# A change to a kernel

A Trainium2 kernel in raw Bass. Each change is traced through the code before it is run; then its result is given, and at the end why.

## The inputs

From the reference program:

~~~python
D_MODEL = 1024
BATCH = 1
SEQ = 512
DEPTH = 1
GRID_W = 64
POOL_WINDOWS = (2, 4, 8, 16)
POOL_WIDTH = D_MODEL // 2
POOL_GROUP = POOL_WIDTH // len(POOL_WINDOWS)
ATTN_HEADS = 8
HEAD_DIM = (D_MODEL // 2) // ATTN_HEADS
ATTN_WIDTH = ATTN_HEADS * HEAD_DIM
MIX_WIDTH = POOL_WIDTH + ATTN_WIDTH
WIN_ROWS_MAX = 8
WIN_COLS = 16
N_EXPERTS = 16
EC_CAPACITY = 2
D_EXPERT = 2 * D_MODEL
PLE_DIM = 256
RMS_EPS = 1e-6
DEPTH_2 = 2
N_A_LAYERS = DEPTH_2 // 2
N_B_LAYERS = DEPTH_2 - N_A_LAYERS
EPS = 1e-6
CHUNK = 128
A_WIDTH = 2 * D_MODEL
A_GROUP_WIDTH = 256
A_GROUPS = A_WIDTH // A_GROUP_WIDTH
HEAD_DIM_2 = 128
DILATED_GROUPS = ((128, 1), (512, 4), (2048, 16))
N_GROUPS = len(DILATED_GROUPS)
Q_HEADS_PER_GROUP = D_MODEL // HEAD_DIM_2
KV_HEADS_PER_GROUP = 2
Q_PER_KV = Q_HEADS_PER_GROUP // KV_HEADS_PER_GROUP
N_Q_HEADS = N_GROUPS * Q_HEADS_PER_GROUP
N_KV_HEADS = N_GROUPS * KV_HEADS_PER_GROUP
B_WIDTH = Q_HEADS_PER_GROUP * HEAD_DIM_2
BAND = 128
def setup_inputs(seed=0):
    out = dict(first_inputs(seed))
    for name, value in second_inputs(seed + 1).items():
        if name != "x":
            out[name + "_2"] = value
    return out
def setup_inputs(seed=0):
    import zlib
    import numpy as np
    out = dict(_drawn_inputs(seed))
    spreads = {}
    factors = {'norm_mix': 4.053,
     'pool_scale': 4.054,
     'q_norm': 8.0,
     'k_norm': 8.0,
     'rpb': 5.334,
     'norm_ffn': 4.328,
     'norm_ple': 8.0,
     'norm_ple_post': 6.953,
     'a_ada_b_2': 8.0,
     'a_norm_g_2': 6.822,
     'a_sgu_g_2': 8.0,
     'a_b_spatial_2': 8.0,
     'kv_ada_b_2': 8.0,
     'kv_norm_g_2': 8.0,
     'k_norm_g_2': 8.0,
     'b_ada_b_2': 8.0,
     'b_norm_g_2': 8.0,
     'b_q_norm_g_2': 8.0}
    for name, (base, spread) in spreads.items():
        noise = np.random.default_rng([zlib.crc32(name.encode()), seed]).standard_normal(out[name].shape)
        drawn = base * np.exp(spread * noise) if base else spread * noise
        out[name] = __import__('jax').numpy.asarray(drawn.astype(out[name].dtype))
    for name, factor in factors.items():
        out[name] = (out[name] * factor).astype(out[name].dtype)
    return out
~~~

## The kernel

This version passes the check below. Parts that the changes do not touch are left out, as marked.

~~~python
from contextlib import ExitStack
import numpy as np
import concourse.bass as bass
from concourse import mybir
P = 128
D = 1024
KD = D // P
S = 512
NT = S // P
HD1, H1 = 64, 8
ROWS, COLS = 8, 64
WIN = 16
NE, CAP, F = 16, 64, 2048
# ... lines 14 to 17 left out
SLAB = 2048
SLAB_E = 2 * SLAB
SLABS_E = 12
RING_E = 9
TURN = 3
ADDS = 8 * NE
# ... lines 24 to 37 left out
def grid_constants():
    i = np.arange(P)
    ident = np.eye(P, dtype=np.float32)
# ... lines 41 to 51 left out
    early = np.concatenate([ident, blocks, jmod, stack], axis=1)
# ... lines 53 to 59 left out
    wins = np.concatenate([window(1, (0, 1, 2)), window(0, (0, 1)), window(3, (2, 3)), ident], axis=1)
# ... lines 61 to 69 left out
def bass_kernel(nc, a, out):
# ... lines 71 to 77 left out
    with ExitStack() as ctx:
# ... lines 79 to 82 left out
        RAW = [at(f"raw{i}", 16 + 8 * i, [P, SLAB]) for i in range(RING)]
        WHI = [at(f"w_hi{i}", 48 + 16 * i, [P, SLAB], F32R) for i in range(2)]
        WLO = [at(f"w_lo{i}", 56 + 16 * i, [P, SLAB], F32R) for i in range(2)]
# ... lines 86 to 89 left out
        E_PLACES = (172, 206.84375, 32, 16, 48, 112, 64, 140, 96)
        WE = [at(f"w_expert{i}", kb, [P, SLAB_E]) for i, kb in enumerate(E_PLACES)]
# ... lines 92 to 109 left out
        XE = at("chosen", 128, [P, KD // 2, P])
        XG = at("gathered_rows", 130, [P, 512])
        HT = at("hidden_t", 188, [P, KD, P])
        GSIL = at("gate_silu", 197, [P, D])
        HR = at("hidden_rows", 197, [P, D])
# ... lines 115 to 123 left out
        PROJ_HI = at("w_proj_hi", 96, [P, SLAB], F32R)
        PROJ_LO = at("w_proj_lo", 104, [P, SLAB], F32R)
        PTOK = at("p_tok", 104, [P, NT, 256])
        WORK = [at(f"topk_work{i}", 132 + 2 * i, [NE, S]) for i in range(2)]
        MASK = at("topk_mask", 136, [NE, S])
        TIES = at("rank_ties", 128, [P, S])
        ABOVE = at("rank_above", 132, [P, SLAB])
        WR = at("w_router_sb", 194.5, [P, KD, P // 4])
        FOLD = at("router_fold", 195.5, [P, NE])
        AFF = at("affinity", 192.5, [P, NT, NE + 1])
        POS = at("position", 193, [P, NT, NE + 1])
# ... lines 135 to 156 left out
        CE = at("const_early", 201, [P, 3 * P + CAP])
# ... lines 158 to 162 left out
        ident, blocks64, jmod = CE[:, 0:P], CE[:, P:2 * P], CE[:, 2 * P:3 * P]
# ... lines 164 to 194 left out
        stream, n_of, before = [], {"W": [], "A": []}, {}
# ... lines 196 to 212 left out
        def tm_slabs(w, k0=0, cols=2, c0=0):
            return [[slab("W", tm_src(w, k0 + 4 * s, c0 + 512 * h)) for s in range(2)] for h in range(cols)]
# ... lines 215 to 262 left out
        def note_norm(k):
# ... lines 264 to 266 left out
            for kc in range(KD):
                if k == 0 and kc == 6:
                    note(("cols",), "dve")
# ... lines 270 to 306 left out
        for h in range(2):
            for t in range(NT):
                note(("wout", h, t), "dve")
                for u in ((), (0,), (1,), (2, 3))[t] if h else ():
                    note(("turn", u, 0), "act")
                    note(("turn", u, 1), "dve")
# ... lines 313 to 405 left out
                note(("q2ss", 0, 0), "act", 2)
            for key in ends_in(u - 1) if u else []:
                if key[0] == "q2":
                    note(("q2ss",) + key[1:], "act", 2)
            if u == 18:
                note(("nm_t",), "dve", 2)
            if u == 19:
                note(("l_t",), "dve", 2)
            if u == 20:
                note(("dilated",), "dve", 2)
            if u:
                note(("t", u - 1), "act", 5)
            for key in ends_in(u):
                note_chunk(key)
            if u:
                note(("o", u - 1), "o", 6 + (u - 1) % 2)
        note_chunk(("z", 4))
        note(("w_t",), "dve", 2)
        note(("w_d",), "dve", 5)
        note_chunk(("z", 5))
        Z_STEPS = (3, 3, 3, 3, 2, 2, 0, 0)
        for h in range(H2):
            note(("comb", h), "dve", 3 + h % 2)
            count["lo"] += 1
            if h == 2:
                note_chunk(("z", 6))
            if h == 5:
                note_chunk(("z", 7))
        ring[0] = 5
        for h in range(2):
            for t in range(NT):
                note(("bo", h, t), "dve")
        def bank(key):
            return PS[fills[key][3]]
        def fill_no(key):
            return fills[key][0] + 1
        PS = [ctx.enter_context(nc.psum_tensor(f"bank{i}", [P, 512], F32)) for i in range(8)]
        def sem(name):
# ... lines 444 to 449 stand in the diff
        f_hi, f_lo = sem("split_hi"), sem("split_lo")
        freed = {"act": sem("bank_read_by_act"), "dve": sem("bank_read_by_dve"), "lo": f_lo,
                 "head": sem("head_scaled"), "o": sem("outputs_copied")}
        ada_fold = sem("ada_folded")
        s_const, s_rows, s_x = sem("consts_loaded"), sem("rows_loaded"), [sem(f"x_loaded{t}") for t in range(NT)]
        s_wins, s_ga, s_wp, s_cnt = sem("windows_loaded"), sem("gate_a_bias"), sem("w_pool_loaded"), sem("counts_loaded")
        s_rpb, s_pad, s_bias = sem("rpb_loaded"), sem("rpb_zeroed"), sem("bias_loaded")
        s_init, s_cols, s_csil, s_cexp = sem("dve_init"), sem("cols_ready"), sem("c_silu"), sem("c_exp")
        n_sq, n_ms, n_sqrt, n_rstd, n_xn, n_xa = (sem(x) for x in ("norm_sq", "norm_ms", "norm_sqrt", "norm_rstd", "norm_x", "norm_x_act"))
        h_sq, h_rec = sem("head_sq"), sem("head_rec")
        p_step = sem("pool_step")
        a_nm, a_exp, a_rr, a_nrm = sem("neg_max"), sem("exp_done"), sem("row_rec"), sem("probabilities")
        s_grow, s_late, s_wr, s_p, s_wz = sem("gain_row"), sem("late_loaded"), sem("router_loaded"), sem("p_loaded"), sem("router_padded")
        r_used, k_step, k_exp = sem("router_step"), sem("topk_step"), sem("router_exp")
        s_xr, s_shift = sem("rows_rooted"), sem("logits_shifted")
        x_upd = sem("x_updated")
        s_store = sem("stored")
        m_x, m_xt, m_s, m_h, m_c = (sem(x) for x in ("e_gathered", "e_chosen_turned", "e_sel_turned", "e_hidden_turned", "e_combined"))
        v_silu, v_xg, v_xe, v_st, v_ht, v_y = (sem(x) for x in ("e_silu", "e_rows", "e_chosen", "e_sel_t", "e_hidden_t", "e_y"))
        d_selg, d_sel, d_cur, d_hid, d_add = (sem(x) for x in ("e_selg", "e_sel", "e_cur", "e_hidden", "e_added"))
        g_small, s_ws, s_bs, s_gb = sem("gmlp_step"), sem("w_spatial_loaded"), [sem("b_spatial0"), sem("b_spatial1")], sem("gate_b_bias")
        c_step, c_exp = sem("merge_step"), sem("merge_exp")
        c_mid, d_own, d_dil = sem("merge_sum"), sem("own_rows_weighed"), sem("dilated_rows_weighed")
        kv_full, b_full = sem("kv_norm_scaled"), sem("b_norm_scaled")
        used_by, halves = {}, [0]
        def tm_used(ws, key):
            halves[0] += 1
            used_by[ws[0]] = (half_used, halves[0])
            used_by[ws[1]] = (filled, fill_no(key))
        for i, w in W_IN.items():
            used_by[w] = (filled, fill_no(("in", 2 * i + 1)))
        tm_used(W_V[0], ("v", 3))
        for h in range(2):
            tm_used(W_OUT[h], ("wout", h, 3))
        used_by[W_PROJ] = (filled, fill_no(("proj", 1, 3)))
        for h in range(2):
            tm_used(W_PGATE[h], ("pgate", h, 3))
        for h in range(4):
# ... lines 488 to 511 left out
        def down_slab(i):
            return 2 * (i % 2) + i // 2
        def e_last(kb):
            last = NE * SLABS_E - 1
            return last - (last - E_PLACES.index(kb)) % RING_E + 1
# ... lines 517 to 531 left out
        n_half, n_half_ms = sem("norm_first_half"), sem("norm_first_half_ms")
# ... lines 533 to 563 left out
        LGX = at("logits_x", 193.5, [P, NT, NE])
# ... lines 565 to 567 left out
        M8 = FSM[0:NE, 32:40]
        RANK_GE, RANK_GT, RANK_EQ, RANK = FSM[:, 40:44], FSM[:, 44:48], FSM[:, 48:52], FSM[:, 52:56]
        k_rank, k_rank_sum = sem("rank_counted"), sem("rank_summed")
        ONEROW = bass.AP(ONES.ap().tensor, ONES.ap().offset, [[ONES.ap().ap[0][0], NE], [0, S]])
        V_NORMED = 7
        e_sq, v_sq, g_act, x_mul, s_ada, g_mul = sem("e_sq"), sem("v_sq"), sem("gmlp_act"), sem("x_mul"), sem("ada_scaled"), sem("gated_values")
# ... lines 574 to 586 left out
        def _(sp):
# ... lines 588 to 603 left out
                sp.dma_start(raw3(n, src.shape[1]), src).then_inc(loaded[slot(n)], 16)
            wg, wu = (a[x][0].rearrange("e (s p k) f -> e s p (k f)", p=P, k=2) for x in ("w_gate", "w_up"))
            wd = a["w_down"][0].rearrange("e (s p k) d -> e s p (k d)", p=P, k=4)
            def load_expert(e, i, place):
                src = (wg, wu)[i // 4][e, i % 4] if i < 8 else wd[e, down_slab(i - 8)]
                sp.dma_start(WE[place][:, :], src).then_inc(e_loaded[place], 16)
            for n in range(1, N_E - 1):
                load(n)
                if n == 4:
                    sp.dma_start(CW[:, :], c_wins).then_inc(s_wins, 16)
                if n == 10:
                    load_expert(0, 1, 1)
            sp.wait_ge(filled, fill_no(("ot1", 3)))
            sp.dma_start(PTOK[:, :, :], a["p"][0, 0].rearrange("(t p) d -> p t d", p=P)).then_inc(s_p, 16)
            sp.dma_start(CL[:, :], c_late).then_inc(s_late, 16)
            sp.dma_start(QGS, c_steep).then_inc(s_late, 16)
            sp.wait_ge(filled, fill_no(("pool", 3)))
            sp.dma_start(GROW[:, :], bc(a["norm_ffn"], 0, D)).then_inc(s_grow, 16)
            sp.wait_ge(s_wz, 1)
            sp.dma_start(WR[:, :, 0:NE], a["w_router"][0].rearrange("(k p) e -> p k e", p=P)).then_inc(s_wr, 16)
            load(N_E - 1)
            for g in range(RING_E):
                if g == 1:
                    continue
                if g == 2:
                    for n in (N_E - 3, N_E - 2):
                        _, kind, i = stream[n]
                        sp.wait_ge(lo_ready, i + 1) if kind == "W" else sp.wait_ge(ada_fold, fold_done(i))
                if g == 3:
                    _, kind, i = stream[N_E - 4]
                    sp.wait_ge(lo_ready, i + 1) if kind == "W" else sp.wait_ge(ada_fold, fold_done(i))
                    sp.wait_ge(lo_ready, W_PROJ + 1)
                if g == 4:
                    sp.wait_ge(*used_by[W_OUT[1][0]])
                if g == 5:
                    sp.wait_ge(filled, fill_no(("wout", 1, 3)))
                if g == 7:
                    sp.wait_ge(filled, fill_no(("logits",)))
# ... lines 642 to 653 stand in the diff
                _, kind, i = stream[n]
                if n < N_E + RING:
                    sp.wait_ge(e_used, e_last(16 + 16 * (slot(n) // 2)))
                if n == N_E + RING:
                    sp.wait_ge(e_used, e_last(140))
                    sp.dma_start(GROW_E[:, :], bc(a["norm_ple_post"], 0, D)).then_inc(s_grow, 16)
                if kind == "W" and i == W_AV[0][0]:
                    sp.wait_ge(d_add, ADDS)
                    sp.dma_start(WS_IN[:, :, :], a["a_w_spatial_2"][0].rearrange("g t s -> t g s")).then_inc(s_ws, 16)
                    sp.dma_start(GATE_A[:, :], bc(a["a_ada_b_2"], 2 * D, D)).then_inc(s_ga, 16)
                    sp.dma_start(GATE_B[:, :], bc(a["b_ada_b_2"], 2 * D, D)).then_inc(s_gb, 16)
                if kind == "W" and i in W_AU:
                    g = W_AU.index(i)
                    if g >= 2:
                        sp.wait_ge(freed["dve"], fills[("am", g - 2, 1)][2])
                    sp.dma_start(BS[g % 2][:, :], bc(a["a_b_spatial_2"], g * P, P)).then_inc(s_bs[g % 2], 16)
                load(n)
            rows_out = out[0].rearrange("(t p) d -> p t d", p=P)
            sp.wait_ge(x_upd, 28)
            sp.dma_start(rows_out[:, :, 0:512], X[:, :, 0:512]).then_inc(s_store, 16)
            for t in range(NT):
                sp.wait_ge(x_upd, 29 + t)
                sp.dma_start(rows_out[:, t, 512:D], X[:, t, 512:D]).then_inc(s_store, 16)
            sp.wait_ge(s_store, 16 * (NT + 1))
        @block.gpsimd
        def _(pool):
            nc.gpsimd.memset(RPB[:, :, :], 0.0).then_inc(s_pad, 1)
            pool.wait_ge(s_pad, 1)
            pool.dma_start(RPB[:, :, WIN:WIN + 31], a["rpb"][0]).then_inc(s_rpb, 16)
            pool.wait_ge(s_rpb, 16)
            for r in range(ROWS):
                pool.dma_start(bass.AP(rpb_wide.tensor, r * H1 * ROWS * 63, [[ROWS * 63, H1], [1, ROWS * 63]]),
                               RPB[:, r:r + ROWS, :].rearrange("h k j -> h (k j)")).then_inc(s_rpb, 16)
            pool.dma_start(rpb_wide[ROWS * H1 * ROWS * 63:].rearrange("(a b) -> a b", a=1), RPB[0:1, 0, 0:16]).then_inc(s_rpb, 16)
            pool.wait_ge(s_rpb, 16 * (ROWS + 2))
            pool.wait_ge(filled, fill_no(("in", 4)))
            for half in range(2):
                pool.dma_start(BIAS[half * 64:(half + 1) * 64, :, :].rearrange("p k j -> p (k j)"),
# ... lines 692 to 735 left out
        def _(pe):
# ... lines 737 to 748 left out
            def keep_busy(key, n):
                before_ = fills[key][4]
                pe.wait_ge(freed[fills[before_][1]], fills[before_][2])
                for _ in range(n):
                    nc.tensor.transpose(bank(key)[:, 0:P], ident, ident)
            def norm_by_tiles(k):
                banks = {}
                def turn(chunks, t):
                    pe.wait_ge(*rows_scaled(k, t, chunks[0] // 4))
                    for kc in chunks:
                        if t == 0:
                            banks[kc] = begin(("norm", k, kc))
                        last = nc.tensor.transpose(banks[kc][:, t * P:(t + 1) * P], XNORM[k][:, t, kc * P:(kc + 1) * P], ident)
                        if t == NT - 1:
                            last.then_inc(filled, 1)
                for t in range(NT - 1):
                    for chunks in (range(0, 4), range(4, KD)):
                        turn(chunks, t)
                    if t:
                        keep_warm(banks[0], NT - 1, 10 if t == 1 else 4)
                for chunks in (range(0, 4), range(4, KD)):
                    turn(chunks, NT - 1)
            def keep_warm(b, t, n):
                for _ in range(n):
                    nc.tensor.transpose(b[:, t * P:(t + 1) * P], ident, ident)
            def norm(k):
                banks = []
                for chunks in (range(0, 4), range(4, KD)) if k in (3, 4) else (range(0, 6), range(6, KD)):
                    for t in range(NT):
                        pe.wait_ge(*rows_scaled(min(k, 4), t, chunks[0] // 4))
                        for kc in chunks:
                            if t == 0:
                                banks.append(begin(("norm", k, kc)))
                            last = nc.tensor.transpose(grid_tile(banks[kc], t) if k == 0 else banks[kc][:, t * P:(t + 1) * P],
                                                       XNORM[k][:, t, kc * P:(kc + 1) * P], ident)
                            if t == NT - 1:
                                last.then_inc(filled, 1)
                    if k == 0 and chunks[0] == 0:
                        pe.wait_ge(s_rows, 16 * (len(COL_ROWS) + 2))
                        b = begin(("cols",))
                        nc.tensor.transpose(b[:, 0:NCOL], ROWS_IN[0:NCOL, :], ident[0:NCOL, 0:NCOL]).then_inc(filled, 1)
# ... lines 790 to 792 left out
            def fm_chunk(w, c, key, ah, al, f0=None):
                hi, lo = slab_ready(w)
                b = begin(key)
                for kc in range(KD):
                    if f0 is not None:
                        pe.wait_ge(f_lo, f0 + kc + 1)
                    cols = slice(kc * 256 + c * P, kc * 256 + (c + 1) * P)
                    mm(b[:, :], hi[:, cols], ah[:, kc, :], start=(kc == 0), stop=False)
                    mm(b[:, :], hi[:, cols], al[:, kc, :], start=False, stop=False)
                    last = mm(b[:, :], lo[:, cols], ah[:, kc, :], start=False, stop=(kc == KD - 1))
                last.then_inc(filled, 1)
            def tm_unit(ws, keys, ah, al, f0=None, halves=(0, 1), between=None, ahead=None, by_chunks=False):
                banks = []
                for s in range(2):
# ... lines 807 to 821 left out
                    for t in range(NT):
# ... lines 823 to 827 left out
                        for k in range(4):
# ... lines 829 to 833 left out
                            first, final = s == 0 and k == 0, s == 1 and k == 3
                            mm(b[:, :], a_hi, hi[:, r], start=first, stop=False)
# ... lines 836 to 872 left out
            def first_chunks():
                w = W_IN[HEADS1[0] // 2]
                banks = {}
                def products(c, kc, weights, x, start=False, stop=False):
                    cols = slice(kc * 256 + c * P, kc * 256 + (c + 1) * P)
                    return mm(banks[c][:, :], weights[:, cols], x[:, kc, :], start=start, stop=stop)
# ... lines 879 to 904 left out
            def in_step(s):
# ... lines 906 to 908 left out
                cols = slice(kc * 256 + j % 2 * P, kc * 256 + (j % 2 + 1) * P)
                mm(b[:, :], hi[:, cols], AH[:, kc, :], start=(kc == 0), stop=False)
                mm(b[:, :], hi[:, cols], AL[:, kc, :], start=False, stop=False)
                last = mm(b[:, :], lo[:, cols], AH[:, kc, :], start=False, stop=(kc == KD - 1))
# ... lines 913 to 917 left out
            for i in range(N1 + 1):
# ... lines 919 to 933 left out
                for x in range(2):
                    if i:
# ... lines 936 to 938 left out
                        for k in range(len(kts)):
                            last = nc.tensor.transpose(b[:, k * P:(k + 1) * P], SP1[2 * ((i - 1) % 2) + x][:, k * P:(k + 1) * P],
                                                       ident)
# ... lines 942 to 963 left out
            def turn_rows(t):
                pe.wait_ge(*rows_scaled(1, t))
                for x in range(2):
                    b = begin(("turn", t, x))
                    for k in range(4):
                        last = nc.tensor.transpose(b[:, k * P:(k + 1) * P], XNORM[1][:, t, (4 * x + k) * P:(4 * x + k + 1) * P],
                                                   ident)
# ... lines 971 to 974 left out
            for h in range(2):
# ... lines 976 to 978 left out
                if h == 0:
                    pe.wait_ge(s_p, 16)
                    for c in range(2):
                        b = begin(("pt", c))
                        for t in range(NT):
                            last = nc.tensor.transpose(b[:, t * P:(t + 1) * P], PTOK[:, t, c * P:(c + 1) * P], ident)
# ... lines 985 to 987 left out
            for t in range(NT):
# ... lines 989 to 992 left out
                pe.wait_ge(freed["act"], fills[("turn", t, 0)][2])
                pe.wait_ge(freed["dve"], fills[("turn", t, 1)][2])
# ... lines 995 to 1002 left out
            def projected(h, t):
                b = begin(("proj", h, t))
                for k in range(2):
                    r = slice(k * D + h * 512, k * D + (h + 1) * 512)
                    p_h, p_l = PH[:, k, t * P:(t + 1) * P], PL[:, k, t * P:(t + 1) * P]
                    mm(b[:, :], p_h, hi[:, r], start=(k == 0), stop=False)
                    mm(b[:, :], p_h, lo[:, r], start=False, stop=False)
                    last = mm(b[:, :], p_l, hi[:, r], start=False, stop=(k == 1))
                last.then_inc(filled, 1)
            projected(0, 0)
            b = begin(("logits_t",))
            for t in range(NT):
                if t == 0:
                    pe.wait_ge(freed["act"], fills[("logits",)][2])
                last = mm(b[:, t * NE:(t + 1) * NE], LGT[:, t * P:(t + 1) * P], FOLD[:, :], start=True, stop=True)
            last.then_inc(filled, 1)
            projected(0, 1)
            pe.wait_ge(k_step, 5)
            b = begin(("aff_b",))
            for t in range(NT):
                last = nc.tensor.transpose(b[:, t * P:(t + 1) * P], column_of(AFF, t, 0, P), ident)
            last.then_inc(filled, 1)
            b = begin(("aff_t",))
            for t in range(NT):
                last = nc.tensor.transpose(b[0:NE, t * P:(t + 1) * P], AFF[:, t, 0:NE], ident)
            last.then_inc(filled, 1)
            for i in range(2, 2 * NT):
                projected(i // NT, i % NT)
            def turn_ranks():
                b = begin(("pos_t",))
                for i, (rows, n) in enumerate(((MASK, 1), (WORK[1], 2))):
                    pe.wait_ge(k_step, 5 + 16 + n)
                    for t in range(NT):
                        last = nc.tensor.transpose(b[:, (i * NT + t) * NE:(i * NT + t + 1) * NE], rows[:, t * P:(t + 1) * P],
                                                   ident[0:NE, 0:NE])
                last.then_inc(filled, 1)
            def gather():
                for t in range(NT):
                    for x in range(2):
# ... lines 1042 to 1051 stand in the diff
                    last = nc.tensor.transpose(PS[7][:, t * P:(t + 1) * P], SELG[:, t, :], ident)
                last.then_inc(m_s, 1)
            def turn_hidden(half):
                for j in range(4):
                    cols = HR[:, half * 512:(half + 1) * 512].rearrange("p (c k) -> p k c", k=4)[:, j, :]
                    last = nc.tensor.transpose(PS[half][:, j * P:(j + 1) * P], cols, ident)
                last.then_inc(m_h, 1)
            def expert_in(place, k, b0):
                for n in range(2):
                    for x in range(2):
                        c0 = k % 2 * F + x * D + n * 512
                        last = mm(PS[b0 + n][HALF[x], :], XE[:, k % 4, HALF[k // 4]], WE[place][:, c0:c0 + 512],
# ... lines 1064 to 1069 stand in the diff
                    for x in range(2):
                        c0 = k * D + x * 512
                        last = mm(PS[4][HALF[x], :], HT[:, 4 * q + k, HALF[half]], WE[place][:, c0:c0 + 512],
                                  start=(i == 0 and k == 0), stop=(i == 7 and k == 3), skip_group_check=True)
                if i % 2:
                    last.then_inc(e_used, 1)
            def combine(t, base_):
                if t:
                    pe.wait_ge(d_add, base_ + 2 * t)
                for x in range(2):
                    mm(PS[6 + x][:, :], SELT[HALF[x], t * P:(t + 1) * P], Y[HALF[x], :], start=True, stop=True
                       ).then_inc(m_c, 1)
            pe.wait_ge(freed["act"], fills[("proj", 1, 0)][2])
            pe.wait_ge(d_sel, 1)
# ... lines 1084 to 1101 stand in the diff
                        expert_out(g % RING_E, n - 16)
                    if n == 0 and not first:
                        pe.wait_ge(v_y, e)
                        pe.wait_ge(v_st, e)
                    if 1 <= n <= 4 and not first:
                        combine(n - 1, e * 8 - 8)
                    if n == 5 and first:
                        turn_ranks()
                    if n == 9:
                        if first:
                            pe.wait_ge(freed["dve"], COUNT_BEFORE_E["dve"])
                        else:
                            pe.wait_ge(d_add, e * 8)
                        pe.wait_ge(d_selg, e + 1)
                        turn_selection()
                    if n == 15:
                        pe.wait_ge(d_sel, e + 2)
                        gather()
                        for half in range(2):
# ... lines 1121 to 1127 stand in the diff
                for i_e in range(1, TURN + 1):
# ... lines 1129 to 1135 stand in the diff
                       ).then_inc(m_c, 1)
            def x_turned(chunks):
                for t in range(NT):
                    pe.wait_ge(d_add, ADDS - 8 + max(4, 2 * t + 2))
                    for kc in chunks:
                        b = begin(("norm", 2, kc)) if t == 0 else bank(("norm", 2, kc))
                        last = nc.tensor.transpose(b[:, t * P:(t + 1) * P], X[:, t, kc * P:(kc + 1) * P], ident)
                        if t == NT - 1:
                            last.then_inc(filled, 1)
            def first_gates():
                banks = []
                for s in range(2):
                    w = W_PGATE[0][s]
                    hi, lo = w_hi(w), w_lo(w)
                    pe.wait_ge(hi_ready, w + 1)
                    for n, (x, weights) in enumerate(((AH, hi), (AH, lo), (AL, hi))):
                        if n == 1:
                            pe.wait_ge(lo_ready, w + 1)
                        for kc in range(4 * s, 4 * s + 4):
                            if n != 1:
                                pe.wait_ge(f_lo if n else f_hi, 18 + kc + 1)
                            for t in range(NT):
                                key = ("pgate", 0, t)
                                if s == 0 and n == 0 and kc == 0:
                                    banks.append(begin(key, ends_next=False))
                                last = mm(banks[t][:, :], x[:, kc, t * P:(t + 1) * P], weights[:, kc % 4 * 512:(kc % 4 + 1) * 512],
                                          start=(s == 0 and n == 0 and kc == 0), stop=(n == 2 and kc == KD - 1))
                                if n == 2 and kc == KD - 1:
                                    ends(key)
                                    last.then_inc(filled, 1)
                        if s == 0 and n == 0:
                            x_turned(range(4, KD))
                    if s == 0:
                        last.then_inc(half_used, 1)
            x_turned(range(0, 4))
            for h in range(2):
                if h == 0:
                    first_gates()
                else:
                    tm_unit(W_PGATE[h], [("pgate", h, t) for t in range(NT)], AH, AL)
                if h == 0:
                    pe.wait_ge(s_ws, 16)
                    for i in range(2):
                        b = begin(("ws", i))
                        for g in range(4):
                            last = nc.tensor.transpose(b[:, g * P:(g + 1) * P], WS_IN[:, 4 * i + g, :], ident)
# ... lines 1182 to 1212 left out
            def first_keys():
                hi, lo = slab_ready(W_K[0])
                banks = {}
                for n in range(KD + 2):
                    if n < KD:
                        pe.wait_ge(f_lo, 50 + n + 1)
                    for c, kc in ((0, n), (1, n - 2)):
# ... lines 1220 to 1223 left out
                        cols = slice(kc * 256 + c * P, kc * 256 + (c + 1) * P)
                        mm(banks[c][:, :], hi[:, cols], BH[:, kc, :], start=(kc == 0), stop=False)
                        mm(banks[c][:, :], hi[:, cols], BL[:, kc, :], start=False, stop=False)
                        last = mm(banks[c][:, :], lo[:, cols], BH[:, kc, :], start=False, stop=(kc == KD - 1))
# ... lines 1228 to 1257 left out
            for t in range(NT):
                b = begin(("v0", t))
                for c in range(KV2):
                    last = nc.tensor.transpose(b[:, c * P:(c + 1) * P], VF[:, c, t * P:(t + 1) * P], ident)
# ... lines 1262 to 1273 left out
            def chunk_step(key, kc):
# ... lines 1275 to 1277 left out
                cols = slice(kc * 256 + j % 2 * P, kc * 256 + (j % 2 + 1) * P)
                mm(b[:, :], hi[:, cols], AH[:, kc, :], start=(kc == 0), stop=False)
                mm(b[:, :], hi[:, cols], AL[:, kc, :], start=False, stop=False)
                last = mm(b[:, :], lo[:, cols], AH[:, kc, :], start=False, stop=(kc == KD - 1))
# ... lines 1282 to 1284 left out
            def rows_turned(key, src):
                b = begin(key)
                for t in range(NT):
                    last = nc.tensor.transpose(b[0:H2, t * P:(t + 1) * P], src[:, t * H2:(t + 1) * H2], ident)
                last.then_inc(filled, 1)
            def rows_back(key, srcs):
                b = begin(key)
                for i, src in enumerate(srcs):
                    for t in range(NT):
                        last = nc.tensor.transpose(b[:, (i * NT + t) * H2:(i * NT + t + 1) * H2], src[:, t * P:(t + 1) * P],
                                                   ident[0:H2, 0:H2])
                last.then_inc(filled, 1)
            pe.wait_ge(freed["act"], fills[("v0", 3)][2])
            for u in range(NU + 1):
                if u < NU:
                    d, t, h, keys, n = pair2(u)
                    b = begin(("s", u))
                    for x in range(2):
                        pe.wait_ge(freed["head"], fills[("q2", 2 * d, h + x)][2])
                        for k, (kg, kt) in enumerate(keys if d else keys[:1]):
                            cols = P if d else n
                            last = mm(b[:, x * 256 + k * P:x * 256 + k * P + cols], QB[kg][:, h + x, t * P:(t + 1) * P],
                                      K2[:, kg, h // 4, kt * P:kt * P + cols], start=True, stop=True)
# ... lines 1308 to 1320 left out
                if u:
# ... lines 1322 to 1324 left out
                    for x in range(2):
                        for k in range(len(keys)):
                            last = nc.tensor.transpose(b[:, x * 256 + k * P:x * 256 + (k + 1) * P],
                                                       SP2[2 * ((u - 1) % 2) + x][:, k * P:(k + 1) * P], ident)
# ... lines 1329 to 1350 left out
            def merged(h):
# ... lines 1352 to 1354 left out
                for d in range(2):
                    for t in range(NT):
                        last = mm(tile_of(b[:, :], d, t), O2[d][:, h, t, :], ident, is_transpose=True,
# ... lines 1358 to 1370 left out
        def _(act):
# ... lines 1372 to 1375 left out
            def split_upto(w_last):
                while split_at[0] <= w_last:
# ... lines 1378 to 1382 left out
                    nc.scalar.copy(w_hi(w)[:, :], RAW[slot(n)][:, :]).then_inc(hi_ready, 1)
# ... lines 1384 to 1426 left out
            def norm_hi(k, chunks=range(KD)):
                for kc in chunks:
# ... lines 1429 to 1445 left out
            def attention1():
                for i in range(N1 + 1):
                    j = ended_in(i - 1)
                    if j is not None and j < 4:
                        nc.scalar.copy(UP[:, j, 8:8 + S].rearrange("p (r c) -> p c r", r=ROWS),
# ... lines 1451 to 1459 left out
                    if i:
                        n = item1(i - 1)[4]
                        for x in range(2):
                            b = take(("a1t", i - 1, x))
                            nc.scalar.copy(PT1[x][:, 0:n], b[:, 0:n]).then_inc(freed["act"], 1)
# ... lines 1465 to 1492 left out
            for t in range(NT):
                nc.scalar.copy(V1[:, t, :], take(("v", t))[:, :]).then_inc(freed["act"], 1)
# ... lines 1495 to 1501 left out
            split_upto(W_OUT[0][1] + 1)
            for c in range(2):
                split_hi(("pt", c), PH[:, c, :])
            split_upto(W_OUT[1][1] + 1)
            def turned_rows(t):
                if t == 0:
                    act.wait_ge(f_lo, f[0])
                if t >= 2:
                    act.wait_ge(r_used, t - 1)
                nc.scalar.copy(XT4[t % 2 * 2], take(("turn", t, 0))[:, :]).then_inc(freed["act"], 1)
            for t in range(NT):
                act.wait_ge(freed["dve"], fills[("wout", 1, t)][2])
                if t:
                    act.wait_ge(n_sq, 4 + t)
                square_row(1, t, JUNK_MIX[:, :])
                if t:
                    turned_rows(t - 1)
            turned_rows(NT - 1)
            roots(1)
            nc.scalar.copy(LGT, take(("logits",))[:, :]).then_inc(freed["act"], 1)
            tables(ACT.Exp)
            act.wait_ge(s_shift, 1)
            nc.scalar.activation(LGX[:, :, :], LGX[:, :, :], ACT.Exp).then_inc(k_exp, 1)
            act.wait_ge(n_rstd, small_step(1, 0))
            for t in range(NT):
                act.wait_ge(filled, fill_no(("turn", t, 1)))
                nc.scalar.activation(XNORM[1][:, t, :], XNORM[1][:, t, :], ACT.Identity, scale=RSTD[:, t:t + 1]).then_inc(s_xr, 1)
            for h in range(2):
                for t in range(NT):
                    nc.scalar.copy(E_[:, t, h * 512:(h + 1) * 512], take(("proj", h, t))[:, :]).then_inc(freed["act"], 1)
            def square_ple(t):
                act.wait_ge(freed["act"], fills[("proj", 1, t)][2])
                if t:
                    act.wait_ge(e_sq, t)
                nc.scalar.activation(JUNK[:, :], E_[:, t, :], ACT.Square, accum_out=ESS[:, t:t + 1]).then_inc(e_sq, 1)
            def rows_in(n):
                act.wait_ge(m_x, n)
                nc.scalar.copy(XG[:, :], PS[5][:, :]).then_inc(v_xg, 1)
            def chosen_out(n):
# ... lines 1541 to 1548 stand in the diff
            act.wait_ge(e_sq, NT)
            with act.Fori(0, NE) as e:
                act.wait_ge(e_used, e * SLABS_E + 4)
                for h in range(2):
                    nc.scalar.activation(GSIL[:, h * 512:(h + 1) * 512], PS[h][:, :], ACT.Silu).then_inc(v_silu, 1)
                act.wait_ge(m_s, e + 1)
                nc.scalar.copy(SELT[:, :], PS[7][:, :]).then_inc(v_st, 1)
                rows_in(e + 2)
                for h in range(2):
# ... lines 1558 to 1564 stand in the diff
            split_upto(W_PGATE[0][0])
            norm_hi(2, range(0, 4))
            split_upto(W_PGATE[0][1])
            norm_hi(2, range(4, KD))
            act.wait_ge(d_add, ADDS)
            for t in range(NT):
                square_row(2, t, XNORM[2][:, t, :])
            roots(2)
            act.wait_ge(k_step, 25)
            nc.scalar.activation(ERSTD, ESS, ACT.Sqrt).then_inc(k_exp, 1)
            tables(ACT.Sigmoid)
            for h in range(2):
                split_upto(W_PGATE[h][1] + 1)
                for t in range(NT):
                    i = 4 * h + t
                    b = take(("pgate", h, t))
                    if i >= 2:
                        act.wait_ge(x_upd, i - 1)
                    if i == 0:
                        act.wait_ge(n_rstd, small_step(2, 0))
                    nc.scalar.activation(SQ[i % 2][:, :], b[:, :], ACT.Sigmoid, scale=RSTD[:, t:t + 1]).then_inc(freed["act"], 1)
                    if h == 1:
                        act.wait_ge(x_upd, t + 1)
                        square_half(3, t, 0, SSH).then_inc(n_half, 1)
                    if h == 1 and t:
                        act.wait_ge(x_upd, 4 + t)
                        square_half(3, t - 1, 1, SS).then_inc(n_sq, 1)
            tables(ACT.Sqrt)
            act.wait_ge(x_upd, 8)
            square_half(3, NT - 1, 1, SS).then_inc(n_sq, 1)
            roots(3)
            act.wait_ge(n_rstd, small_step(3, 0))
            for x in range(2):
                for t in (1, 3):
                    nc.scalar.activation(XNORM[3][:, t, half(x)], X[:, t, half(x)], ACT.Identity, scale=RSTD[:, t:t + 1]
                                         ).then_inc(n_xa, 1)
            norm_full(3)
            split_upto(W_AV[0][1])
            tables(ACT.Gelu_apprx_tanh)
# ... lines 1604 to 1637 left out
            for kc in range(KD):
                b = take(("norm", 4, kc))
                scaled(b[:, :], NORM_MUL[4](kc), NORM_ADD[4](kc), kv_full)
                nc.scalar.copy(XT[:, kc, :], b[:, :]).then_inc(freed["act"], 1)
# ... lines 1642 to 1648 left out
            for c in range(KV2):
                nc.scalar.copy(VF[:, c, :], take(("vf", c))[:, :]).then_inc(freed["act"], 1)
# ... lines 1651 to 1657 left out
            for t in range(NT):
                nc.scalar.copy(V2[:, 1:3, t, :], take(("v12", t))[:, :].rearrange("p (g d) -> p g d", g=2)
# ... lines 1660 to 1662 left out
            for t in range(NT):
                nc.scalar.copy(V2[:, 0, t, :], take(("v0", t))[:, 0:256]).then_inc(freed["act"], 1)
# ... lines 1665 to 1677 left out
            for u in range(NU + 1):
# ... lines 1679 to 1687 left out
                if u:
# ... lines 1689 to 1694 left out
                    nc.scalar.copy(PT2[(u - 1) % 2][:, :].rearrange("p (x n) -> p x n", x=2)[:, :, 0:n],
# ... lines 1696 to 1724 left out
            for h in range(H2):
# ... lines 1726 to 1732 left out
                nc.scalar.copy(BH[:, h, :], FULL[h % 2][:, :]).then_inc(f_hi, 1)
# ... lines 1734 to 1736 left out
        def _(dve):
# ... lines 1738 to 1885 left out
            nc.vector.tensor_copy(PCOL[:, 0:NCOL], take(("cols",))[:, 0:NCOL]).then_inc(freed["dve"], 1)
# ... lines 1887 to 1948 left out
            nc.vector.tensor_reduce(FOLD[:, :], ident.rearrange("p (j e) -> p e j", j=4)[:, 0:NE, :], AX.X, ALU.add
# ... lines 1950 to 1952 left out
            def turned_rows(t):
                if t >= 2:
                    dve.wait_ge(r_used, t - 1)
                nc.vector.tensor_copy(XT4[t % 2 * 2 + 1], take(("turn", t, 1))[:, :]).then_inc(freed["dve"], 1)
# ... lines 1957 to 1979 left out
            lg = b[:, 0:NT * NE].rearrange("p (t e) -> p t e", e=NE)
            dve.wait_ge(n_rstd, small_step(1, 0))
            tt(LGX[:, :, :], lg, spread(RSTD, NE), ALU.mult).then_inc(freed["dve"], 1)
# ... lines 1983 to 1985 left out
            tt(LGX[:, :, :], LGX[:, :, :], spread(RMX, NE), ALU.subtract).then_inc(s_shift, 1)
# ... lines 1987 to 1991 left out
            tt(AFF[:, :, 0:NE], LGX[:, :, :], spread(RRC, NE), ALU.mult).then_inc(k_step, 1)
# ... lines 1993 to 2019 left out
            for r in range(CAP // 8):
                left = WORK[r % 2][:, :] if r else take(("aff_t",))[0:NE, :]
# ... lines 2022 to 2033 left out
            nc.vector.tensor_copy(POS[:, :, 0:NE], b[:, 0:NT * NE].rearrange("p (t e) -> p t e", e=NE)).then_inc(k_step, 1)
            dve.wait_ge(k_step, n + 3)
            tt(POS[:, :, 0:NE], b[:, NT * NE:2 * NT * NE].rearrange("p (t e) -> p t e", e=NE), POS[:, :, 0:NE], ALU.mult
# ... lines 2037 to 2043 left out
            def hidden(e):
                dve.wait_ge(e_used, e * SLABS_E + 8)
                for h in range(2):
                    dve.wait_ge(v_silu, e * 2 + (h + 1))
                    r = slice(h * 512, (h + 1) * 512)
                    tt(HR[:, r], GSIL[:, r], PS[2 + h][:, :], ALU.mult).then_inc(d_hid, 1)
# ... lines 2050 to 2052 left out
            dve.wait_ge(m_x, 1)
            select_inputs(lambda t: POS[:, t, 1:2])
            hidden(0)
            with dve.Fori(1, NE) as e:
# ... lines 2057 to 2066 left out
                dve.wait_ge(m_x, e + 1)
                select_inputs(lambda t: POSN[:, t:t + 1])
                for j in range(8):
                    add_combined(j, e * 8 - 8, PS[6 + j % 2])
                hidden(e)
            for j in range(8):
                add_combined(j, 8 * NE - 8, PS[j])
# ... lines 2074 to 2267 left out
~~~

## The check

Each version is built for the chip and then run in the instruction-level simulator with its race detector on. The run must end, and the outputs must be finite and agree with the reference within bounds. A version can fail by a data race, a semaphore race, a deadlock, NaN or inf, wrong values, a read of memory that it has not written, or a refusal by the build. The simulator fills memory that was never written with NaN and refuses most reads of bytes that still belong to an earlier tile.

## Change 1, to the kernel above

~~~diff
--- before.py
+++ after.py
@@ -444,6 +444,7 @@
             return ctx.enter_context(nc.semaphore(name))
         loaded = [sem(f"slab_loaded{i}") for i in range(RING)]
         hi_ready, lo_ready = sem("w_hi_ready"), sem("w_lo_ready")
+        e_half = sem("expert_half_slab_used")
         half_used, e_used = sem("first_slab_used"), sem("expert_slab_used")
         e_loaded = [sem(f"expert_loaded{i}") for i in range(RING_E)]
         filled = sem("bank_filled")
@@ -642,12 +643,16 @@
                 if g == 8:
                     sp.wait_ge(filled, fill_no(("proj", 1, 3)))
                 load_expert(0, g, g)
+            for x in range(2):
+                sp.wait_ge(e_half if x == 0 else e_used, 1)
+                sp.dma_start(WE[0][:, x * SLAB:(x + 1) * SLAB], wd[0, down_slab(RING_E - 8)][:, x * SLAB:(x + 1) * SLAB]
+                             ).then_inc(e_loaded[0], 16)
             with sp.Fori(0, NE // TURN) as turn:
-                for q in range(TURN * SLABS_E):
+                for q in range(1, TURN * SLABS_E + 1):
                     sp.wait_ge(e_used, turn * (TURN * SLABS_E) + (q + 1))
                     r = q + RING_E
                     load_expert(turn * TURN + r // SLABS_E, r % SLABS_E, r % RING_E)
-            for g in range(RING_E + NE // TURN * TURN * SLABS_E, NE * SLABS_E):
+            for g in range(1 + RING_E + NE // TURN * TURN * SLABS_E, NE * SLABS_E):
                 sp.wait_ge(e_used, g - RING_E + 1)
                 load_expert(g // SLABS_E, g % SLABS_E, g % RING_E)
             for n in range(N_E, len(stream)):
@@ -1042,10 +1047,10 @@
                         last = mm(PS[5][HALF[x], :], SEL[:, t, :], XNORM[1][:, t, x * 512:(x + 1) * 512],
                                   start=(t == 0), stop=(t == NT - 1), skip_group_check=True)
                 last.then_inc(m_x, 1)
-            def turn_chosen():
-                for c in range(KD // 2):
+            def turn_chosen(chunks=range(KD // 2), to=PS[6]):
+                for c in chunks:
                     cols = XG[:, c // 2 * 256:(c // 2 + 1) * 256].rearrange("p (j k) -> p k j", k=2)[:, c % 2, :]
-                    last = nc.tensor.transpose(PS[6][:, c * P:(c + 1) * P], cols, ident)
+                    last = nc.tensor.transpose(to[:, c * P:(c + 1) * P], cols, ident)
                 last.then_inc(m_xt, 1)
             def turn_selection():
                 for t in range(NT):
@@ -1064,6 +1069,7 @@
                                   start=(k == 0), stop=(k == KD - 1), skip_group_check=True)
                 if k % 2:
                     last.then_inc(e_used, 1)
+                return last
             def expert_out(place, i):
                 q, half = i // 4, i // 2 % 2
                 for k in (2 * (i % 2), 2 * (i % 2) + 1):
@@ -1084,18 +1090,24 @@
             pe.wait_ge(s_xr, NT)
             gather()
             pe.wait_ge(freed["dve"], fills[("aff_b",)][2])
-            pe.wait_ge(v_xg, 1)
-            turn_chosen()
+            for x in range(2):
+                pe.wait_ge(v_xg, x + 1)
+                turn_chosen((2 * x, 2 * x + 1), PS[6 - 2 * x])
             pe.wait_ge(freed["act"], COUNT_BEFORE_E["act"])
             def expert(e, turn, i_e, first=False):
                 for n in range(2 * SLABS_E):
                     g = i_e * SLABS_E + n // 2
                     if n == 0:
-                        pe.wait_ge(v_xe, e + 1)
+                        pe.wait_ge(v_xe, 1 if first else e + 2)
+                    if n == 2 and first:
+                        pe.wait_ge(v_xe, 2)
                     if n % 2 == 0:
-                        pe.wait_ge(e_loaded[g % RING_E], turn * (16 * TURN * SLABS_E // RING_E) + 16 * (g // RING_E + 1))
+                        by_halves = 16 if g % RING_E == 0 and g else 0
+                        pe.wait_ge(e_loaded[g % RING_E], turn * (16 * TURN * SLABS_E // RING_E) + (16 * (g // RING_E + 1) + by_halves))
                     if n < 16:
-                        expert_in(g % RING_E, n % 8, 2 * (n // 8))
+                        last = expert_in(g % RING_E, n % 8, 2 * (n // 8))
+                        if n == 0 and first:
+                            last.then_inc(e_half, 1)
                     else:
                         if n in (16, 20):
                             pe.wait_ge(v_ht, e * 2 + (1 + (n == 20)))
@@ -1121,7 +1133,7 @@
                             pe.wait_ge(d_hid, e * 2 + (half + 1))
                             turn_hidden(half)
                     if n == 18:
-                        pe.wait_ge(v_xg, e + 2)
+                        pe.wait_ge(v_xg, e + 3)
                         turn_chosen()
             expert(0, 0, 0, first=True)
             with pe.Fori(0, NE // TURN) as turn:
@@ -1129,7 +1141,7 @@
                     expert(turn * TURN + i_e, turn, i_e)
             pe.wait_ge(v_st, NE)
             pe.wait_ge(v_y, NE)
-            pe.wait_ge(v_xe, NE + 1)
+            pe.wait_ge(v_xe, NE + 2)
             for t in range(NT):
                 for x in range(2):
                     mm(PS[2 * t + x][:, :], SELT[HALF[x], t * P:(t + 1) * P], Y[HALF[x], :], start=True, stop=True
@@ -1541,8 +1553,13 @@
                 act.wait_ge(m_xt, n)
                 nc.scalar.copy(XE[:, :, :], PS[6][:, :].rearrange("p (c j) -> p c j", c=KD // 2)).then_inc(v_xe, 1)
             square_ple(0)
-            rows_in(1)
-            chosen_out(1)
+            act.wait_ge(m_x, 1)
+            for x in range(2):
+                nc.scalar.copy(XG[:, x * 256:(x + 1) * 256], PS[5][:, x * 256:(x + 1) * 256]).then_inc(v_xg, 1)
+            for x in range(2):
+                act.wait_ge(m_xt, x + 1)
+                nc.scalar.copy(XE[:, 2 * x:2 * x + 2, :], PS[6 - 2 * x][:, x * 256:(x + 1) * 256].rearrange("p (c j) -> p c j", c=2)
+                               ).then_inc(v_xe, 1)
             for t in range(1, NT):
                 square_ple(t)
             tables(ACT.Silu)
@@ -1558,7 +1575,7 @@
                     act.wait_ge(m_h, e * 2 + (h + 1))
                     nc.scalar.copy(HT[:, 4 * h:4 * h + 4, :], PS[h][:, :].rearrange("p (c j) -> p c j", c=4)
                                    ).then_inc(v_ht, 1)
-                chosen_out(e + 2)
+                chosen_out(e + 3)
                 act.wait_ge(e_used, e * SLABS_E + SLABS_E)
                 nc.scalar.copy(Y[:, :], PS[4][:, :]).then_inc(v_y, 1)
             tables(ACT.Sqrt)
~~~

### Trace

1. Hunks in order.
   - Semaphore `e_half` is added.
   - SP: slab 9 goes to `WE[0]` as two 2048-column DMAs. The loop becomes q = 1..36 and the tail starts at 190.
   - PE `turn_chosen` takes chunks and a target bank.
   - `expert_in` returns `last`.
   - PE prologue: two turns, into PS[6] and PS[4]. Waits on `v_xe` and `e_loaded` are renumbered, and `e_half` is raised at n == 0 of expert 0.
   - PE n == 18 waits for `v_xg` e+3, and the final `v_xe` wait is NE+2.
   - ACT prologue: two half copies into XG and two into XE. The loop uses `chosen_out(e + 3)`.

2. Is the first half of slab 0 finished when `e_half` rises? At n = 0, k = 0, so `c0 = k % 2 * F + x * D + n * 512` covers 0, 512, 1024 and 1536 plus 512 columns each: 0..2047, exactly `SLAB`. `last` is the final matmul of that k, and matmuls complete in program order per the Trainium skill's TensorE page. Since k % 2 = 0, `e_used` is not also attached to it. At n = 1 the columns are 2048..4095, and `e_used` becomes 1. The DMA into columns 0..2047 waits for `e_half` 1, and the other for `e_used` 1. Each half overwrites only columns already read.

3. Is the source right? Global slab 9 is expert 0, i = 9, so `down_slab(1)` = 2. The new line has `RING_E - 8` = 1, the same argument. The row of `wd` is 4 × 1024 = 4096 columns, split at 2048 on both sides.

4. Loader loop.
   - Turn 0, q = 1: wait `e_used` 2, r = 10, expert 0 slab 10, place 1.
   - Turn 0, q = 36: wait 37, r = 45, expert 3 slab 9, place 0.
   - Turn 1, q = 1: wait 38, global 46, place 1. Nothing is skipped or repeated.
   - Turn 4, q = 36: wait 181, global 189, expert 15 slab 9.
   - Tail: 190 and 191, waits 182 and 183. All 192 slabs are loaded, each waiting for the slab nine earlier.

5. Counts on `e_loaded[0]`: slab 0 gives 16 and slab 9 gives 32 more, so 48. Slab 18 makes 64, 27 makes 80, 36 makes 96. PE waits:
   - g = 0: 16, no extra.
   - g = 9: 16·2 + 16 = 48.
   - g = 18: 48 + 16 = 64.
   - Turn 1, g = 18 (global 54): 64 + 48 + 16 = 128. By direct count, global 54 is the seventh load, 16·7 + 16 = 128.
   - Turn 4, g = 45 (global 189): 256 + 96 + 16 = 368, against 22 loads × 16 + 16 = 368.

   g = 0 occurs only in the first call, because the loop has i_e from 1.

6. Can a wait on `e_loaded[0]` be met by a mixture? The two halves are in flight together on one semaphore, the hazard the Trainium skill's DMA page warns of. The only wait spanning them is 48, which needs every increment of both. The wait for 16 was passed before `e_half` could rise. Slab 18 is issued after `e_used` 10, which follows the wait for 48. Other places have no extra DMA, and their count is unchanged since `by_halves` is 0 there.

7. Could SP stall the start? PE reaches n = 0 needing only slab 0 loaded and `v_xe` 1. SP issues slabs 0 to 8 before it waits for `e_half`, and PE's n = 1 needs nothing further. No cycle arises.

8. Gather prologue. `gather()` ends with `m_x` 1. ACT copies PS[5] columns 0:256 and then 256:512 into XG, with `v_xg` 1 and 2. In `turn_chosen`, chunks 0 and 1 read `XG[:, 0:256]`, and chunks 2 and 3 read 256:512. PE waits 1 before the first pair and 2 before the second. Transposes for c = 2, 3 land at `to[:, 256:512]` of PS[4]. ACT reads `PS[6 - 2 * x][:, x * 256:(x + 1) * 256]`, which is PS[6] 0:256 and PS[4] 256:512. Written and read columns coincide.

9. PSUM collisions in this part: ACT may read PS[5] while PE writes PS[6], and may read PS[6] while PE writes PS[4]. By the time PE writes PS[4], `v_xg` 2 has ended the PS[5] reads. No two engines share a bank here. The XE halves are disjoint bytes: chunks 0:2, then 2:4.

10. Does PE use XE chunks too early? n = 0, 1 read `k % 4` = 0, 1 after `v_xe` 1. n = 2 reads chunk 2 after `v_xe` 2. Later k = 4..7 come after both.

11. Is PS[4] free when chunks 2 and 3 are turned? Previously its first expert write was at n == 16, after the n == 9 wait on the DVE count. Now the write comes after `d_sel` 1, the waits on ("proj",1,0) and ("aff_b",), and `v_xg`. `v_xg` is raised by ACT after all its projection copies in a FIFO queue, so an ACT reader is past. DVE readers up to aff_b are past. Only a later DVE reader, such as ("aff_t",), placed in bank 4 would collide. The bank table is in left-out lines, so no fault can be drawn from it. If pos_t used bank 4, its write at n == 5 follows `v_xe` 2 at n == 2.

12. After the prologue, who next writes these banks? `expert_out` writes PS[4] at n = 16 with ACT's read closed by `v_xe` 2, and `start=(i == 0 and k == 0)` resets accumulation per half. PS[5] is rewritten by the gather at n == 15, after `v_xg` 2. PS[6] is rewritten at n == 18, after `v_xe` 2.

13. Steady counts. Initial `v_xg`, `m_xt` and `v_xe` are each 2.
    - Expert e: `rows_in` brings `v_xg` to e+3, and PE waits e+3 at n == 18. `turn_chosen` brings `m_xt` to e+3, and `chosen_out(e + 3)` waits for that. `v_xe` becomes e+3.
    - Expert 1 needs the copy made during e = 0: 3, and the wait is e + 2 = 3. Expert 15: 17.
    - Final: 2 + 16 = 18 = NE + 2.
    - `m_x` still gains one per gather, so `rows_in(e + 2)` stays right.

    XG is overwritten at `m_x` e+2, after the earlier transposes in PE order.

14. Legality: the copies are ACT reads of PSUM and writes to SBUF, and the transposes are fp32 with `ident` as before. One semaphore is added and no SBUF. Whether any left-out line waits on `v_xe` or `v_xg` is not visible.

15. Weighing: loader indices, semaphore totals and bank hand-overs all close in the printed lines. The riskiest new access is the early transpose into PS[4]. It is closed for ACT by `pe.wait_ge(v_xg, x + 1)` and for DVE, up to aff_b, by the aff_b wait; the unseen placement of aff_t is the remaining doubt. The forecast is that the version will pass.

Verdict before the run: it passes the check (chance of passing: 83 in 100).

### Result

The version passed the check. It also gave the right result on a Trainium2 chip.

## Why change 1 passed

A near version failed with a data race:

~~~text
PsumBankConflict: PSUM bank conflict (core 0): Activation READ(bank6) and the earlier PE WRITE(bank6) both use PSUM bank 6, partitions 0-31, and nothing orders them: the earlier instruction is PE instruction #1005 and engine Activation is only synchronized with PE instructions through #1003.
Prior Instruction I-2134 :  PE Matmult out=[dt.float32@bank6_set+384:[[512, 128], [1, 128]]] in=[dt.float32@const_early_153_set:[[448, 128], [1, 128]], dt.float32@gathered_rows_98_set+257:[[512, 128], [2, 128]]] start_tensor_calc=True stop_tensor_calc=True is_transpose=True tile_size=(128, 128) tile_position=(0, 0)  update:S[e_chosen_turned]++1
[cut]
~~~

From that version to this one:

~~~diff
--- before.py
+++ after.py
@@ -1048,8 +1048,8 @@
                                   start=(t == 0), stop=(t == NT - 1), skip_group_check=True)
                 last.then_inc(m_x, 1)
-            def turn_chosen(chunks=range(KD // 2)):
+            def turn_chosen(chunks=range(KD // 2), to=PS[6]):
                 for c in chunks:
                     cols = XG[:, c // 2 * 256:(c // 2 + 1) * 256].rearrange("p (j k) -> p k j", k=2)[:, c % 2, :]
-                    last = nc.tensor.transpose(PS[6][:, c * P:(c + 1) * P], cols, ident)
+                    last = nc.tensor.transpose(to[:, c * P:(c + 1) * P], cols, ident)
                 last.then_inc(m_xt, 1)
             def turn_selection():
@@ -1093,5 +1093,5 @@
             for x in range(2):
                 pe.wait_ge(v_xg, x + 1)
-                turn_chosen((2 * x, 2 * x + 1))
+                turn_chosen((2 * x, 2 * x + 1), PS[6 - 2 * x])
             pe.wait_ge(freed["act"], COUNT_BEFORE_E["act"])
             def expert(e, turn, i_e, first=False):
@@ -1559,5 +1559,5 @@
             for x in range(2):
                 act.wait_ge(m_xt, x + 1)
-                nc.scalar.copy(XE[:, 2 * x:2 * x + 2, :], PS[6][:, x * 256:(x + 1) * 256].rearrange("p (c j) -> p c j", c=2)
+                nc.scalar.copy(XE[:, 2 * x:2 * x + 2, :], PS[6 - 2 * x][:, x * 256:(x + 1) * 256].rearrange("p (c j) -> p c j", c=2)
                                ).then_inc(v_xe, 1)
             for t in range(1, NT):
~~~

The tightest place is the split prologue. PE turns chunks 2 and 3 after only `pe.wait_ge(v_xg, x + 1)`, and ACT raises `v_xg` to 2 before it waits on `m_xt` at all. So while ACT copies chunks 0 and 1 out of PSUM after `m_xt` 1, nothing stops PE writing chunks 2 and 3. `PS[6 - 2 * x]` on both sides sends the second pair to bank 4, so read and write are in different banks.

The near version kept both pairs in bank 6. Its message names the pair. PE #1005 writes `bank6_set+384` from `gathered_rows` offset 257, step 2: that is chunk 3, which raises `e_chosen_turned`. ACT, synchronized only through PE #1003, reads bank 6. #1003 fits the end of the first pair, `m_xt` 1, so the reader is likely the first XE copy. The columns differ (0:256 against 256:512), but the rule goes by bank and partitions. The message states it, and the Trainium skill's PSUM page says the same: two engines on one bank × quadrant collide even at disjoint columns.

Bank 4 is read by ACT before `v_xe` 2, which PE awaits at `n == 2`, and its next write in the lines that name their bank is `expert_out` at n = 16; the bank of pos_t, turned at `n == 5`, is in left-out lines, but that write too follows `v_xe` 2.

The trace in hindsight. The forecast was right. Step 9 decided it: ACT may read PS[6] while PE writes PS[4]. Step 8 matched the columns on both sides. Recounted, the values 64, 128 and 368 on `e_loaded[0]`, the tail slabs 190 and 191, and the final `v_xe` of 18 all hold. Step 11 left open whether a DVE reader later than aff_b, such as aff_t, uses bank 4; the bank table is left out, so the step rested on unseen lines. The clean race-detector run shows no such conflict in the simulator, and the chip gave the right result in its run. Step 14 left open a wait on `v_xe` or `v_xg` in unseen lines; the pass shows none that breaks the run there.

To carry over. When a PSUM hand-over between PE and ACT is split into halves so that the second write can overlap the first read, check that the halves lie in different banks (or quadrants), since disjoint columns of one bank do not suffice.
